# Starting credits for the bank-release semaphores in the merge, output-projection and MLP loops

A Trainium2 kernel in raw Bass, reviewed for correctness before it was run.

## The reference

~~~python
import jax, jax.numpy as jnp
from jax import lax
import numpy as np
D_MODEL = 1024
BATCH = 1
SEQ = 512
DEPTH = 2
D_A = D_MODEL
H_A = 4
DV_A = D_A // H_A
DK_A = DV_A // 2
QK_A = H_A * DK_A
CONV_W = 5
CHUNK = 64
D_B = D_MODEL
N_B = 64
H_B = D_B // N_B
DECAY_LORA = max(32, int(round(1.8 * D_B ** 0.5 / 32)) * 32)
AAA_LORA = max(32, int(round(1.8 * D_B ** 0.5 / 32)) * 32)
GATE_LORA = max(32, int(round(0.6 * D_B ** 0.8 / 32)) * 32)
D_FF = 4 * D_MODEL
RW_SIZES = (D_B, D_B, D_B, DECAY_LORA, DECAY_LORA, AAA_LORA, AAA_LORA, GATE_LORA)
N_RW = sum(RW_SIZES)
IN_SIZES = (2 * QK_A, D_A, D_A, 4 * H_A, N_RW, D_MODEL, D_MODEL)
N_IN = sum(IN_SIZES)
LN_EPS = 1e-5
MH_EPS = 1e-5
GN_EPS = 64e-5
NORM_EPS = 1e-12
kernel_name = 'bidir_mlstm_rwkv7_gated_hybrid_deepnorm_adaln'
def layer_norm(x, g, b, eps=LN_EPS):
    xf = x.astype(jnp.float32)
    mu = jnp.mean(xf, -1, keepdims=True)
    var = jnp.mean(jnp.square(xf - mu), -1, keepdims=True)
    return ((xf - mu) * lax.rsqrt(var + eps) * g + b).astype(x.dtype)
def head_norm(x, eps):
    x = x.astype(jnp.float32)
    mu = jnp.mean(x, -1, keepdims=True)
    var = jnp.mean(jnp.square(x - mu), -1, keepdims=True)
    return (x - mu) * lax.rsqrt(var + eps)
def split_cols(z, sizes):
    out, start = [], 0
    for s in sizes:
        out.append(z[..., start:start + s])
        start += s
    return out
def token_shift(z, mu_prev, mu_next):
    z_prev = jnp.pad(z[:, :-1], ((0, 0), (1, 0), (0, 0)))
    z_next = jnp.pad(z[:, 1:], ((0, 0), (0, 1), (0, 0)))
    return z + mu_prev * (z_prev - z) + mu_next * (z_next - z)
def centred_dwconv(x, w, b):
    pad = w.shape[0] // 2
    y = lax.conv_general_dilated(x, w[:, None, :].astype(x.dtype), window_strides=(1,),
                                 padding=[(pad, pad)], dimension_numbers=('NWC', 'WIO', 'NWC'),
                                 feature_group_count=x.shape[-1])
    return y + b
def mlstm_chunkwise(q, k, v, ig, lf):
    B, T, H, DK = q.shape
    DV = v.shape[-1]
    NC = T // CHUNK
    ch = lambda t: t.reshape(B, NC, CHUNK, H, t.shape[-1]).transpose(1, 0, 3, 2, 4)
    chg = lambda t: t.reshape(B, NC, CHUNK, H).transpose(1, 0, 3, 2)
    tril = jnp.tril(jnp.ones((CHUNK, CHUNK), dtype=bool))
    def step(carry, inp):
        C, n, m = carry
        q_c, k_c, v_c, i_c, f_c = inp
        g = jnp.cumsum(f_c, axis=-1)
        d_log = jnp.where(tril, g[..., :, None] - g[..., None, :] + i_c[..., None, :], -jnp.inf)
        m_inter = g + m[..., None]
        m_j = jnp.maximum(jnp.max(d_log, -1), m_inter)
        s = jnp.einsum('bhld,bhsd->bhls', q_c, k_c) * jnp.exp(d_log - m_j[..., None])
        inter = jnp.exp(m_inter - m_j)
        num = jnp.einsum('bhls,bhsv->bhlv', s, v_c) + inter[..., None] * jnp.einsum('bhld,bhdv->bhlv', q_c, C)
        den = jnp.sum(s, -1) + inter * jnp.einsum('bhld,bhd->bhl', q_c, n)
        h = num / jnp.maximum(jnp.abs(den), jnp.exp(-m_j))[..., None]
        g_last = g[..., -1]
        log_w = g_last[..., None] - g + i_c
        m_new = jnp.maximum(g_last + m, jnp.max(log_w, -1))
        keep = jnp.exp(g_last + m - m_new)
        w_tok = jnp.exp(log_w - m_new[..., None])
        C = keep[..., None, None] * C + jnp.einsum('bhs,bhsd,bhsv->bhdv', w_tok, k_c, v_c)
        n = keep[..., None] * n + jnp.einsum('bhs,bhsd->bhd', w_tok, k_c)
        return (C, n, m_new), h
    init = (jnp.zeros((B, H, DK, DV), jnp.float32), jnp.zeros((B, H, DK), jnp.float32),
            jnp.full((B, H), -jnp.inf, jnp.float32))
    _, hs = lax.scan(step, init, (ch(q), ch(k), ch(v), chg(ig), chg(lf)))
    return hs.transpose(1, 0, 3, 2, 4).reshape(B, T, H, DV)
def mlstm_branch(qk, v, o, gates, conv_w, conv_b, ig_b, fg_b, norm_g):
    B, T, _ = v.shape
    qk = jax.nn.silu(centred_dwconv(qk, conv_w, conv_b)).astype(jnp.float32)
    q = qk[..., :QK_A].reshape(B, T, H_A, DK_A)
    k = qk[..., QK_A:].reshape(B, T, H_A, DK_A) * (DK_A ** -0.5)
    vh = v.astype(jnp.float32).reshape(B, T, H_A, DV_A)
    gates = gates.astype(jnp.float32).reshape(B, T, 2, 2, H_A)
    ig = gates[:, :, :, 0] + ig_b
    lf = jax.nn.log_sigmoid(gates[:, :, :, 1] + fg_b)
    h_fwd = mlstm_chunkwise(q, k, vh, ig[:, :, 0], lf[:, :, 0])
    rev = lambda t: jnp.flip(t, axis=1)
    h_bwd = rev(mlstm_chunkwise(rev(q), rev(k), rev(vh), rev(ig[:, :, 1]), rev(lf[:, :, 1])))
    hn = head_norm(h_fwd + h_bwd, MH_EPS).reshape(B, T, D_A) * norm_g
    return (jax.nn.sigmoid(o) * hn).astype(v.dtype)
def rwkv_scan(r, k, v, kk, decay, a, k_a, reverse):
    def step(S, inp):
        r_t, k_t, v_t, kk_t, w_t, a_t = inp
        k_mod = k_t * (1.0 + (a_t - 1.0) * k_a)
        s_kk = jnp.einsum('bhij,bhj->bhi', S, kk_t)
        S = (S * w_t[:, :, None, :] - s_kk[..., None] * (kk_t * a_t)[:, :, None, :]
             + v_t[..., None] * k_mod[:, :, None, :])
        return S, jnp.einsum('bhij,bhj->bhi', S, r_t)
    S0 = jnp.zeros(r.shape[1:] + (r.shape[-1],), jnp.float32)
    _, y = lax.scan(step, S0, (r, k, v, kk, decay, a), reverse=reverse)
    return y
def rwkv_branch(z, mu, w0, w_up, a0, a_up, g_up, k_k, k_a, r_k, gn_g, gn_b):
    B, T, _ = z.shape
    z = token_shift(z, mu[0], mu[1])
    r, k, v, wd_f, wd_b, ad_f, ad_b, gd = split_cols(z, RW_SIZES)
    wd = jnp.stack([wd_f, wd_b])
    ad = jnp.stack([ad_f, ad_b])
    w = -jax.nn.softplus(-(w0[:, None, None, :] + jnp.einsum('dbtr,drc->dbtc', jnp.tanh(wd), w_up))) - 0.5
    decay = jnp.exp(-jnp.exp(w.astype(jnp.float32)))
    a = jax.nn.sigmoid(a0[:, None, None, :] + jnp.einsum('dbtr,drc->dbtc', ad, a_up))
    g = jax.nn.sigmoid(gd) @ g_up
    heads = lambda t: t.reshape(t.shape[:-1] + (H_B, N_B))
    kk = heads(k * k_k).astype(jnp.float32)
    kk = kk / jnp.maximum(jnp.linalg.norm(kk, axis=-1, keepdims=True), NORM_EPS)
    tm = lambda t: jnp.moveaxis(heads(t).astype(jnp.float32), 1, 0)
    r_t, k_t, v_t, kk_t = tm(r), tm(k), tm(v), jnp.moveaxis(kk, 1, 0)
    k_a_h = k_a.reshape(H_B, N_B)
    y_f = rwkv_scan(r_t, k_t, v_t, kk_t, tm(decay[0]), tm(a[0]), k_a_h, False)
    y_b = rwkv_scan(r_t, k_t, v_t, kk_t, tm(decay[1]), tm(a[1]), k_a_h, True)
    y = head_norm(jnp.moveaxis(y_f + y_b, 0, 1), GN_EPS) * gn_g.reshape(H_B, N_B) + gn_b.reshape(H_B, N_B)
    k_sum = k * (2.0 + (a[0] + a[1] - 2.0) * k_a)
    bonus = jnp.sum(heads(r) * heads(k_sum) * r_k, -1, keepdims=True) * heads(v)
    return ((y + bonus).reshape(B, T, D_B) * g).astype(z.dtype)
def setup_inputs(seed: int = 0) -> dict:
    key = jax.random.key(seed)
    ks = iter(jax.random.split(key, 40))
    nrm = lambda shape, s: jax.random.normal(next(ks), shape, jnp.float32) * s
    beta = (8.0 * DEPTH) ** -0.25
    D = D_MODEL
    return {
        'x': nrm((BATCH, SEQ, D), 1.0),
        'c': nrm((BATCH, D), 1.0),
        'ln0_g': 1.0 + nrm((D,), 0.02),
        'ln0_b': nrm((D,), 0.02),
        'ada_w': nrm((DEPTH, D, 6 * D), 0.1 * D ** -0.5),
        'ada_b': nrm((DEPTH, 6 * D), 0.02),
        'w_in': nrm((DEPTH, D, N_IN), D ** -0.5),
        'mlstm_conv_w': nrm((DEPTH, CONV_W, 2 * QK_A), CONV_W ** -0.5),
        'mlstm_conv_b': nrm((DEPTH, 2 * QK_A), 0.02),
        'mlstm_ig_b': nrm((DEPTH, 2, H_A), 0.1),
        'mlstm_fg_b': jnp.linspace(3.0, 6.0, H_A)[None, None, :] + nrm((DEPTH, 2, H_A), 0.1),
        'mlstm_norm_g': 1.0 + nrm((DEPTH, D_A), 0.02),
        'rwkv_mu': jax.random.uniform(next(ks), (DEPTH, 2, N_RW), jnp.float32, 0.0, 0.5),
        'rwkv_w0': jnp.linspace(-6.5, -1.5, D_B)[None, None, :] + nrm((DEPTH, 2, D_B), 0.1),
        'rwkv_w_up': nrm((DEPTH, 2, DECAY_LORA, D_B), 0.5 * DECAY_LORA ** -0.5),
        'rwkv_a0': nrm((DEPTH, 2, D_B), 0.1),
        'rwkv_a_up': nrm((DEPTH, 2, AAA_LORA, D_B), 0.5 * AAA_LORA ** -0.5),
        'rwkv_g_up': nrm((DEPTH, GATE_LORA, D_B), GATE_LORA ** -0.5),
        'rwkv_k_k': 0.85 + nrm((DEPTH, D_B), 0.02),
        'rwkv_k_a': 1.0 + nrm((DEPTH, D_B), 0.02),
        'rwkv_r_k': nrm((DEPTH, H_B, N_B), 0.1),
        'rwkv_gn_g': 1.0 + nrm((DEPTH, D_B), 0.02),
        'rwkv_gn_b': nrm((DEPTH, D_B), 0.02),
        'w_branch_a': nrm((DEPTH, D_A, D), beta * D_A ** -0.5),
        'w_branch_b': nrm((DEPTH, D_B, D), beta * D_B ** -0.5),
        'w_out': nrm((DEPTH, D, D), beta * D ** -0.5),
        'ln1_g': 1.0 + nrm((DEPTH, D), 0.02),
        'ln1_b': nrm((DEPTH, D), 0.02),
        'mlp_w1': nrm((DEPTH, D, D_FF), beta * D ** -0.5),
        'mlp_b1': nrm((DEPTH, D_FF), 0.02),
        'mlp_w2': nrm((DEPTH, D_FF, D), beta * D_FF ** -0.5),
        'mlp_b2': nrm((DEPTH, D), 0.02),
        'ln2_g': 1.0 + nrm((DEPTH, D), 0.02),
        'ln2_b': nrm((DEPTH, D), 0.02),
    }
def reference(x, c, ln0_g, ln0_b, ada_w, ada_b, w_in, mlstm_conv_w, mlstm_conv_b, mlstm_ig_b,
              mlstm_fg_b, mlstm_norm_g, rwkv_mu, rwkv_w0, rwkv_w_up, rwkv_a0, rwkv_a_up, rwkv_g_up,
              rwkv_k_k, rwkv_k_a, rwkv_r_k, rwkv_gn_g, rwkv_gn_b, w_branch_a, w_branch_b, w_out,
              ln1_g, ln1_b, mlp_w1, mlp_b1, mlp_w2, mlp_b2, ln2_g, ln2_b):
    alpha = (2.0 * DEPTH) ** 0.25
    h = layer_norm(x, ln0_g, ln0_b)
    cond = jax.nn.silu(c)
    for l in range(DEPTH):
        sh1, sc1, gt1, sh2, sc2, gt2 = jnp.split(cond @ ada_w[l] + ada_b[l], 6, axis=-1)
        u = h * (1.0 + sc1[:, None]) + sh1[:, None]
        qk, v_a, o_a, gates_a, z_b, gate_a, gate_b = split_cols(u @ w_in[l], IN_SIZES)
        y_a = mlstm_branch(qk, v_a, o_a, gates_a, mlstm_conv_w[l], mlstm_conv_b[l],
                           mlstm_ig_b[l], mlstm_fg_b[l], mlstm_norm_g[l])
        y_b = rwkv_branch(z_b, rwkv_mu[l], rwkv_w0[l], rwkv_w_up[l], rwkv_a0[l], rwkv_a_up[l],
                          rwkv_g_up[l], rwkv_k_k[l], rwkv_k_a[l], rwkv_r_k[l], rwkv_gn_g[l], rwkv_gn_b[l])
        merged = (jax.nn.sigmoid(gate_a) * (y_a @ w_branch_a[l])
                  + jax.nn.sigmoid(gate_b) * (y_b @ w_branch_b[l]))
        h = layer_norm(alpha * h + (1.0 + gt1[:, None]) * (merged @ w_out[l]), ln1_g[l], ln1_b[l])
        u = h * (1.0 + sc2[:, None]) + sh2[:, None]
        f = jnp.square(jax.nn.relu(u @ mlp_w1[l] + mlp_b1[l])) @ mlp_w2[l] + mlp_b2[l]
        h = layer_norm(alpha * h + (1.0 + gt2[:, None]) * f, ln2_g[l], ln2_b[l])
    return h
_drawn_inputs = setup_inputs
def setup_inputs(seed=0):
    import zlib
    import numpy as np
    out = dict(_drawn_inputs(seed))
    spreads = {}
    factors = {'ln0_g': 2.764,
     'ln0_b': 2.732,
     'ada_b': 4.589,
     'mlstm_conv_b': 8.0,
     'mlstm_ig_b': 34.903,
     'mlstm_norm_g': 64.0,
     'rwkv_w_up': 8.0,
     'rwkv_a0': 8.0,
     'rwkv_a_up': 5.045,
     'rwkv_k_k': 64.0,
     'rwkv_k_a': 8.0,
     'rwkv_r_k': 3.144,
     'rwkv_gn_g': 64.0,
     'rwkv_gn_b': 64.0,
     'mlp_b1': 7.909,
     'mlp_b2': 2.875}
    for name, (base, spread) in spreads.items():
        noise = np.random.default_rng([zlib.crc32(name.encode()), seed]).standard_normal(out[name].shape)
        drawn = base * np.exp(spread * noise) if base else spread * noise
        out[name] = __import__('jax').numpy.asarray(drawn.astype(out[name].dtype))
    for name, factor in factors.items():
        out[name] = (out[name] * factor).astype(out[name].dtype)
    return out
~~~

## The kernel before

This version passed the check below.

Parts that the change does not touch are left out, as marked.

~~~python
from contextlib import ExitStack
import numpy as np
import concourse.bass as bass
from concourse import mybir
ALU = mybir.AluOpType
ACT = mybir.ActivationFunctionType
F32 = mybir.dt.float32
BF16 = mybir.dt.bfloat16
ds = bass.ds
P = 128
D = 1024
T = 512
DEPTH = 2
KT = D // P
NT = T // P
HA = 4
DK = 128
DV = 256
FF = 4 * D
FT = FF // P
C = 64
NC = T // C
HP = 8
LORA = 64
GLORA = 160
N_RW = 3 * D + 4 * LORA + GLORA
QK0, V0, O0, G0, Z0 = 0, D, 2 * D, 3 * D, 3 * D + 16
GA0 = Z0 + N_RW
GB0 = GA0 + D
WD0, AD0, GD0 = Z0 + 3 * D, Z0 + 3 * D + 128, Z0 + 3 * D + 256
ALPHA = (2.0 * DEPTH) ** 0.25
DECAY = float(np.exp(-0.5))
LEVELS = 6
BIG = 1e30
# ... lines 35 to 37 left out
COL = {**B0, **{k: 128 + v for k, v in B1.items()}, "ada_b": 256}
CI, CBD, CG, CL, CR, CC = 0, 128, 256, 640, 640 + 12 * 128, 640 + 12 * 128 + 1024
NCONST = CC + 256
# ... lines 41 to 63 left out
def encoder(nc, a, consts, out):
    ctx = ExitStack()
    with ctx:
        def sb(name, shape, dt=F32):
            return ctx.enter_context(nc.sbuf_tensor(name, shape, dt))
# ... lines 69 to 89 left out
        NA = 28100
        arena = sb("arena", [P, NA])
        ps = ctx.enter_context(nc.psum_tensor("ps", [P, 8, 512], F32))
# ... lines 93 to 146 left out
        AQ = [cv(NC, 192) for _ in range(2)]
        G1 = [cv(NC, 192) for _ in range(2)]
        G3 = [cv(NC, 192) for _ in range(2)]
        XT = [cv(NC, P) for _ in range(2)]
# ... lines 151 to 182 left out
        def S(name):
            if name not in sems:
                sems[name] = ctx.enter_context(nc.semaphore(name))
            return sems[name]
        arrived = [ctx.enter_context(nc.semaphore(f"arrived{j}")) for j in range(2)]
        opened = [ctx.enter_context(nc.semaphore(f"opened{j}")) for j in range(2)]
        cleared = [
            "ld_w0", "ld_w1", "ld_w2", "ld_w3", "ld_par", "ld_x", "st_out",
            "p_tr", "v_tr", "p_mm0", "p_mm1", "p_mm2", "p_mm3", "ev0", "ev1", "ev2", "ev3",
            "p_mean", "v_cen", "a_sq", "p_var", "a_std", "v_rstd", "v_nrm", "v_out",
            "g_set", "v_set", "a_set", "v_u",
            "a_c0", "v_s1", "v_s2", "a_act", "v_gate", "a_gate",
# ... lines 195 to 207 left out
        def meet(e):
            e.sem_inc(arrived[0], 1)
            e.wait_ge(opened[0], 1)
            e.sem_inc(arrived[1], 1)
            e.wait_ge(opened[1], 1)
        def meet_sp(e):
# ... lines 214 to 216 left out
            e.sem_clear(opened[1])
            e.sem_inc(opened[0], 1)
            e.wait_ge(arrived[1], 4)
            e.sem_clear(arrived[1])
            e.sem_clear(opened[0])
            e.sem_inc(opened[1], 1)
        block = ctx.enter_context(nc.Block())
        w_in, w_a, w_b, w_o = a["w_in"], a["w_branch_a"], a["w_branch_b"], a["w_out"]
        def ln_pe(p):
            for t in range(KT):
# ... lines 227 to 232 left out
        def ln_act(s, b):
# ... lines 234 to 238 left out
            for t in range(KT):
                s.wait_ge(S("v_nrm"), t + 1)
                s.activation(hT[:, t, :], hT[:, t, :], ACT.Identity, bias=b(t)).then_inc(S("v_out"), 1)
            s.wait_ge(S("v_out"), KT)
        def ln_dve(v, g):
            v.wait_ge(S("p_mean"), 1)
# ... lines 245 to 254 left out
        def modulate(v, first):
            for t in range(KT):
                v.tensor_scalar(uT[:, t, :], hT[:, t, :], mod[:, first + 8 + t, :], mod[:, first + t, :],
                                ALU.mult, ALU.add).then_inc(S("v_u"), 1)
        def load_w(e, slot, src, col, n=P):
            e.dma_start(wt[:, slot, :, 0:n], src.rearrange("(k p) n -> p k n", p=P)[:, :, ds(col, n)])\
             .then_inc(S(f"ld_w{slot}"), 16)
# ... lines 262 to 290 left out
        def _(e):
# ... lines 292 to 298 left out
            with e.Fori(0, DEPTH) as l:
# ... lines 300 to 328 left out
                par(B1["ln2_b"], 1, vec(a["ln2_b"][l]))
                par(B1["b1"], 1, vec(a["mlp_b1"][l]), 32)
                par(0, 2, vec(a["ada_b"][l]), 48)
                for j, n in enumerate(("mlstm_ig_b", "mlstm_fg_b")):
                    for d in range(2):
                        e.dma_start(gbias[32 * d:32 * d + 4, j:j + 1], a[n][l][d].rearrange("(h o) -> h o", o=1))\
                         .then_inc(S("ld_par"), 16)
                ada = a["ada_w"][l].rearrange("(k p) n -> p k n", p=P)
                for s in range(2):
                    e.dma_start(adaw[:, s, :, :], ada[:, :, 512 * s:512 * s + 512]).then_inc(S(f"ld_w{s}"), 16)
                with e.Fori(0, 5) as i:
                    for s in range(2):
                        e.wait_ge(S(f"p_mm{s}"), i + 1)
                        e.dma_start(adaw[:, s, :, :], ada[:, :, ds((2 * i + 2 + s) * 512, 512)])\
                         .then_inc(S(f"ld_w{s}"), 16)
                e.wait_ge(S("ld_w0"), 96)
                meet_sp(e)
                for s, (col, n) in enumerate(((WD0, P), (AD0, P), (GD0, P), (GD0 + P, 32))):
                    load_w(e, s, w_in[l], col, n)
                e.dma_start(wg16, w_in[l].rearrange("(k p) n -> p k n", p=P)[:, :, G0:G0 + 16]).then_inc(S("ld_v"), 16)
                meet_sp(e)
                with e.Fori(0, HA) as h:
                    load_w(e, 0, w_in[l], QK0 + h * DK)
                    load_w(e, 1, w_in[l], QK0 + 512 + h * DK)
                    e.dma_start(wv, w_in[l].rearrange("(k p) n -> p k n", p=P)[:, :, ds(V0 + h * DV, DV)])\
                     .then_inc(S("ld_v"), 16)
                    load_w(e, 2, w_in[l], O0 + h * DV)
                    load_w(e, 3, w_in[l], O0 + P + h * DV)
                    meet_sp(e)
                def rw_loads(hp):
                    for s in range(3):
                        load_w(e, s, w_in[l], Z0 + s * D + hp * P)
                    for j, n in enumerate(("rwkv_w_up", "rwkv_a_up")):
                        e.dma_start(wup[:, j, :], a[n][l].rearrange("d r c -> (d r) c")[:, ds(hp * P, P)])\
                         .then_inc(S("ld_up"), 16)
                    e.dma_start(gup, a["rwkv_g_up"][l][0:P, ds(hp * P, P)]).then_inc(S("ld_up"), 16)
                    e.dma_start(gup2, a["rwkv_g_up"][l][P:GLORA, ds(hp * P, P)]).then_inc(S("ld_up"), 16)
                rw_loads(0)
                meet_sp(e)
                meet_sp(e)
                with e.Fori(1, HP) as hp:
                    rw_loads(hp)
                    meet_sp(e)
                    meet_sp(e)
                meet_sp(e)
                meet_sp(e)
                def merge_loads(n):
                    load_w(e, 0, w_in[l], GA0 + n * P)
                    load_w(e, 1, w_a[l], n * P)
                    load_w(e, 2, w_in[l], GB0 + n * P)
                    load_w(e, 3, w_b[l], n * P)
                def stream(n_iter, col, src):
                    for s in range(4):
                        load_w(e, s, src(s), col(0, s))
                    with e.Fori(1, n_iter) as i:
                        for s in range(4):
                            e.wait_ge(S(f"p_mm{s}"), i)
                            load_w(e, s, src(s), col(i, s))
                    for s in range(4):
                        e.wait_ge(S(f"ld_w{s}"), 16 * n_iter)
                merge_src = [w_in[l], w_a[l], w_in[l], w_b[l]]
                merge_col = [GA0, 0, GB0, 0]
                stream(KT, lambda i, s: merge_col[s] + i * P, lambda s: merge_src[s])
                meet_sp(e)
                stream(2, lambda i, s: i * 512 + s * P, lambda s: w_o[l])
                meet_sp(e)
                meet_sp(e)
                stream(8, lambda i, s: i * 512 + s * P, lambda s: a["mlp_w1"][l])
                meet_sp(e)
                stream(8, lambda i, s: i * P, lambda s: a["mlp_w2"][l][s * D:(s + 1) * D, :])
                meet_sp(e)
                meet_sp(e)
            for t in range(NT):
                e.wait_ge(S("v_tr"), 2 * t + 2)
                e.dma_start(out[0, t * P:(t + 1) * P, :], xtok[:, t, :]).then_inc(S("st_out"), 16)
            e.wait_ge(S("st_out"), 16 * NT)
        @block.tensor
        def _(p):
            p.wait_ge(S("v_set"), 5)
            p.wait_ge(S("ld_par"), 64)
            p.transpose(ps[:, 7, 0:24], prow[0:24, 0, :], ident[0:24, 0:24]).then_inc(S("p_tr"), 1)
            p.wait_ge(S("ld_x"), 16)
            for t in range(KT):
                if t >= 4:
                    p.wait_ge(S("v_tr"), t - 2)
                for q in range(NT):
                    mm = p.transpose(ps[:, t % 4, q * P:(q + 1) * P], xtok[:, q, t * P:(t + 1) * P], ident[:, :])
                mm.then_inc(S("p_tr"), 1)
            p.wait_ge(S("v_tr"), KT + 1)
            ln_pe(p)
            meet(p)
            with p.Fori(0, DEPTH) as l:
                p.wait_ge(S("ld_par"), 16 * 27)
                for b in range(3):
                    n = P if b < 2 else 48
                    mm = p.transpose(ps[:, b, 0:n], prow[0:n, b, :], ident[0:n, 0:n])
                mm.then_inc(S("p_tr"), 1)
# ... lines 426 to 566 left out
                                                  ident[:, :] if k == 0 else Xm[:, c, :], start=True, stop=True)
                                mm.then_inc(S("p_T"), 1)
                            elif k >= 1:
                                p.wait_ge(S("v_R"), 2 * k + q + 1)
                                if k == 1:
                                    p.wait_ge(S("g_Y"), 4 * q + 4)
                                else:
                                    p.wait_ge(S("a_Y"), 2 * (k - 2) + q + 1)
                                for c in cs:
                                    p_c = slice((c % 4) * P, (c % 4 + 1) * P)
                                    if k < LEVELS - 1:
                                        p.matmul(ps[:, 3 * q + 1, p_c], XT[d][:, c, :], Rm[:, c, :], start=True, stop=True)
                                    mm = p.matmul(ps[:, 3 * q + 2, p_c], Rm[:, c, :], XT[d][:, c, :], start=True, stop=True)
                                mm.then_inc(S("p_XY"), 1)
                        if has_chain:
                            cd = 1 - d
                            i, ph = n // 3, n % 3
                            c = i if cd == 0 else NC - 1 - i
                            S_in = Sst[:, (i + 1) % 2, :]
                            if ph == 0:
                                if i >= 1:
                                    p.wait_ge(S("v_S"), i)
                                mm = p.matmul(ps[:, 6, 0:P], G3[cd][:, c, 0:P], Vt[cd][:, c, :], start=True, stop=i == 0)
                                if i:
                                    mm = p.matmul(ps[:, 6, 0:P], AQ[cd][:, c, 0:P], S_in, start=False, stop=True)
                                mm.then_inc(S("p_Z"), 1)
                            elif ph == 1:
                                p.wait_ge(S("a_Z"), i + 1)
                                if i:
                                    p.wait_ge(S("a_y"), i)
                                p.matmul(ps[:, 7, 0:P], XT[cd][:, c, :], Zs, start=True, stop=True).then_inc(S("p_U"), 1)
                            else:
                                p.wait_ge(S("v_U"), i + 1)
                                if i < NC - 1:
                                    p.matmul(ps[:, 6, P:2 * P], Ktk[cd][:, c, :], Vt[cd][:, c, :], start=True, stop=False)
                                    p.matmul(ps[:, 6, P:2 * P], Bt[cd][:, c, :], Us, start=False, stop=True)\
                                     .then_inc(S("p_S"), 1)
                                if i:
                                    p.matmul(ps[:, 7, P:P + C], S_in, AQ[cd][:, c, P:P + C], start=True, stop=False)
                                p.matmul(ps[:, 7, P:P + C], Us, G1[cd][:, c, P:P + C], start=i == 0, stop=False)
                                p.matmul(ps[:, 7, P:P + C], Vt[cd][:, c, :], G3[cd][:, c, P:P + C], start=False, stop=True)\
                                 .then_inc(S("p_Y"), 1)
                rw_regions(p, half, meet)
                with p.Fori(0, KT) as n:
                    for s, x in enumerate((uT, yA, uT, yB)):
                        p.wait_ge(S(f"ld_w{s}"), 16 * n + 16)
                        p.wait_ge(S(f"ev{s}"), n)
                        dense(p, s, s, x).then_inc(S(f"p_mm{s}"), 1)
                meet(p)
                with p.Fori(0, 2) as n:
                    for s in range(4):
                        p.wait_ge(S(f"ld_w{s}"), 16 * n + 16)
                        p.wait_ge(S(f"ev{s}"), n)
                        dense(p, s, s, merged).then_inc(S(f"p_mm{s}"), 1)
                meet(p)
                ln_pe(p)
                meet(p)
                p.wait_ge(S("v_u"), KT)
                with p.Fori(0, 8) as n:
                    for s in range(4):
                        p.wait_ge(S(f"ld_w{s}"), 16 * n + 16)
                        p.wait_ge(S(f"ev{s}"), n)
                        dense(p, s, s, uT).then_inc(S(f"p_mm{s}"), 1)
                meet(p)
                with p.Fori(0, 8) as n:
                    for s in range(4):
                        p.wait_ge(S(f"ld_w{s}"), 16 * n + 16)
                        if s == 0:
                            p.wait_ge(S("ev0"), n)
                        for k in range(KT):
                            mm = p.matmul(ps[:, 0, :], wt[:, s, k, :], ff[:, s * KT + k, :], start=s == 0 and k == 0,
                                          stop=s == 3 and k == KT - 1)
                        mm.then_inc(S(f"p_mm{s}"), 1)
                meet(p)
                ln_pe(p)
                meet(p)
            for t in range(NT):
                for q in range(2):
                    b = 2 * t + q
                    if b >= 4:
                        p.wait_ge(S("v_tr"), b - 3)
                    for c in range(4):
                        mm = p.transpose(ps[:, b % 4, c * P:(c + 1) * P], hT[:, 4 * q + c, t * P:(t + 1) * P], ident[:, :])
                    mm.then_inc(S("p_tr"), 1)
        @block.scalar
        def _(s):
            s.wait_ge(S("v_set"), 7)
            s.wait_ge(S("v_tr"), KT + 1)
            s.activation(cond[:, 0:8, :], lncol[:, 16:24, :], ACT.Sigmoid).then_inc(S("a_set"), 1)
            ln_act(s, lambda t: lncol[:, 8 + t, :])
            meet(s)
            with s.Fori(0, DEPTH) as l:
                meet(s)
                for j, (x, n) in enumerate(((tw, P), (ad, P), (gd, P), (gd2, 32))):
                    s.wait_ge(S("p_mm0"), j + 1)
                    s.activation(x[0:n, :], ps[0:n, j, :], ACT.Identity, scale=mix0[0:n, 24 + j, :]).then_inc(S("a_c0"), 1)
                for j in range(2):
                    s.wait_ge(S("p_mm1"), j + 1)
                    s.activation(gx[:, j, :], ps[0:64, 4 + j, :], ACT.Identity, bias=gbias[:, j:j + 1]).then_inc(S("a_gate"), 1)
                s.wait_ge(S("a_gate"), 2)
                s.activation(gx[:, 2, :], gx[:, 1, :], ACT.Abs).then_inc(S("a_gate"), 1)
                s.wait_ge(S("a_gate"), 3)
                s.activation(gx[:, 3, :], gx[:, 2, :], ACT.Exp, scale=-1.0).then_inc(S("a_gate"), 1)
                s.wait_ge(S("a_gate"), 4)
                s.activation(gx[:, 4, :], gx[:, 3, :], ACT.Ln, bias=1.0).then_inc(S("a_gate"), 1)
                s.wait_ge(S("v_s2"), 4)
                s.activation(tw[:, :], tw[:, :], ACT.Tanh).then_inc(S("a_act"), 1)
                s.activation(gd[:, :], gd[:, :], ACT.Sigmoid).then_inc(S("a_act"), 1)
                s.activation(gd2[:, :], gd2[:, :], ACT.Sigmoid).then_inc(S("a_act"), 1)
                s.wait_ge(S("p_tr"), 1)
                s.activation(acol.rearrange("p a b -> p (a b)"), ps[:, 6, 0:256], ACT.Copy).then_inc(S("a_act"), 1)
                s.wait_ge(S("a_act"), 4)
                meet(s)
                with s.Fori(0, HA) as h:
                    for j in range(2):
# ... lines 682 to 742 left out
                        s.activation(Ep, Lc, ACT.Exp, scale=-DECAY).then_inc(S("a_exp"), 1)
                        s.activation(En, Lc, ACT.Exp, scale=DECAY).then_inc(S("a_exp"), 1)
                        s.wait_ge(S("g_Lx"), 1)
                        if d == 0:
                            s.wait_ge(S("v_kk"), 1)
                        else:
                            s.wait_ge(S("p_bon"), 1)
                        s.activation(Ex, Lx, ACT.Exp, scale=-DECAY).then_inc(S("a_exp"), 1)
                        dst = [Bt[d], Ktk[d]] + [Vt[0]] * (d == 0)
                        for j, z in enumerate(dst):
                            for q in range(2):
                                n = 2 * j + q
                                s.wait_ge(S("p_bt"), n + 1)
                                s.activation(z[:, 4 * q:4 * q + 4, :].rearrange("p a b -> p (a b)"), ps[:, (NC + n) % 6, :],
                                             ACT.Copy).then_inc(S("a_bt"), 1)
                    for n in range(24):
                        if has_inv:
                            k, ph, q = n // 4, n // 2 % 2, n % 2
                            if ph == 1 and k >= 1:
                                s.wait_ge(S("p_XY"), 2 * (k - 1) + q + 1)
                                if k < LEVELS - 1:
                                    s.activation(Xm[:, 4 * q:4 * q + 4, :].rearrange("p a b -> p (a b)"), ps[:, 3 * q + 1, :],
                                                 ACT.Copy).then_inc(S("a_X"), 1)
                                s.activation(XT[d][:, 4 * q:4 * q + 4, :].rearrange("p a b -> p (a b)"), ps[:, 3 * q + 2, :],
                                             ACT.Copy).then_inc(S("a_Y"), 1)
                        if has_chain:
                            cd = 1 - d
                            i, ph = n // 3, n % 3
                            c = i if cd == 0 else NC - 1 - i
                            if ph == 0:
                                s.wait_ge(S("p_Z"), i + 1)
                                if i:
                                    s.wait_ge(S("p_U"), i)
                                s.activation(Zs, ps[:, 6, 0:P], ACT.Copy).then_inc(S("a_Z"), 1)
                            elif ph == 2 and cd == 0:
                                s.wait_ge(S("p_Y"), i + 1)
                                if i == 0 and post:
                                    s.wait_ge(S("v_py"), 1)
                                s.activation(yf[:, c * C:(c + 1) * C], ps[:, 7, P:P + C], ACT.Copy).then_inc(S("a_y"), 1)
                    if has_chain and d == 1:
                        s.wait_ge(S("a_y"), NC)
                    elif has_inv:
                        s.wait_ge(S("a_Y"), 2 * (LEVELS - 1))
                    elif has_chain:
                        s.wait_ge(S("a_Z"), NC)
                rw_regions(s, half, meet)
                with s.Fori(0, KT) as n:
                    for j in range(2):
                        s.wait_ge(S(f"p_mm{2 * j}"), n + 1)
                        s.wait_ge(S(f"v_out"), n)
                        s.activation(sga[:, j, :], ps[:, 2 * j, :], ACT.Sigmoid).then_inc(S(f"ev{2 * j}"), 1)
                meet(s)
                meet(s)
                ln_act(s, lambda t: pcol[:, COL["ln1_b"] + t, :])
                meet(s)
                with s.Fori(0, 8) as n:
                    for j in range(4):
                        s.wait_ge(S(f"p_mm{j}"), n + 1)
                        s.activation(ff[:, 4 * n + j, :], ps[:, j, :], ACT.Relu, bias=pcol[:, COL["b1"] + 4 * n + j, :])\
                         .then_inc(S(f"ev{j}"), 1)
                meet(s)
                meet(s)
                ln_act(s, lambda t: pcol[:, COL["ln2_b"] + t, :])
                meet(s)
        @block.gpsimd
        def _(g):
            meet(g)
            with g.Fori(0, DEPTH) as l:
                meet(g)
                g.memset(wgp, 0.0).then_inc(S("g_set"), 1)
                g.wait_ge(S("g_set"), 1)
                g.wait_ge(S("ld_v"), 16)
                for d in range(2):
                    for j in range(2):
                        g.tensor_copy(wgp[:, :, j, 32 * d:32 * d + 4], wg16[:, :, 8 * d + 4 * j:8 * d + 4 * j + 4])\
                         .then_inc(S("g_set"), 1)
                meet(g)
                with g.Fori(0, HA) as h:
                    meet(g)
                def half(d, has_inv, has_chain, post, first, hp):
                    if first:
                        g.memset(AQ[0], 0.0).then_inc(S("g_dend"), 1)
                        g.memset(AQ[1], 0.0).then_inc(S("g_dend"), 1)
                        g.memset(Bz, 0.0).then_inc(S("g_dend"), 1)
                        g.memset(Kz, 0.0).then_inc(S("g_dend"), 1)
                        g.memset(Vz, 0.0).then_inc(S("g_dend"), 1)
                    if not has_inv:
                        return
                    if d == 0:
                        g.wait_ge(S("v_s2"), 3)
                        if first:
                            g.wait_ge(S("g_dend"), 5)
                        for z in range(2):
                            if z:
                                g.wait_ge(S("g_vz"), 1)
                            g.tensor_copy(Vz[64 * z:64 * z + 64, :, 64 * z:64 * z + 64],
                                          vr[64 * z:64 * z + 64, :].rearrange("p (c t) -> p c t", c=NC)).then_inc(S("g_vz"), 1)
                        g.wait_ge(S("g_vz"), 2)
                    g.wait_ge(S("v_L"), 1)
                    g.wait_ge(S("a_lw"), 1)
                    g.tensor_tensor(Lx, Lc, sw, ALU.subtract).then_inc(S("g_Lx"), 1)
                    if d == 1:
                        g.tensor_copy(Vt[1], Vt[0]).then_inc(S("g_vb"), 1)
                    for c in range(4):
                        g.wait_ge(S("v_g"), 2 * c + 1)
                        for c2 in range(2 * c, 2 * c + 2):
                            g.tensor_tensor(G1[d][:, c2, 0:P], G1[d][:, c2, 0:P], ident[:, :], ALU.add)\
                             .then_inc(S("g_in"), 1)
                    if d == 0:
                        g.wait_ge(S("p_bt"), 6)
                    for q in range(2):
                        g.wait_ge(S("g_in"), 4 * q + 4)
                        for c in range(4 * q, 4 * q + 4):
                            g.tensor_tensor(XT[d][:, c, :], G1[d][:, c, 0:P], maskL[1 - d][0], ALU.mult)\
                             .then_inc(S("g_Y"), 1)
                    g.wait_ge(S("g_Y"), NC)
                rw_regions(g, half, meet)
                for _ in range(3):
                    meet(g)
                with g.Fori(0, 8) as n:
                    for j in range(4):
                        g.wait_ge(S(f"ev{j}"), n + 1)
                        g.tensor_tensor(ff[:, 4 * n + j, :], ff[:, 4 * n + j, :], ff[:, 4 * n + j, :], ALU.mult)\
                         .then_inc(S("g_set"), 1)
                g.wait_ge(S("g_set"), 32)
                for _ in range(3):
                    meet(g)
        @block.vector
        def _(v):
            v.memset(ones[:, :], 1.0).then_inc(S("v_set"), 1)
            v.memset(gbias[:, :], 0.0).then_inc(S("v_set"), 1)
            v.memset(eps[:, 0:1], 1e-5).then_inc(S("v_set"), 1)
            v.wait_ge(S("ld_par"), 64)
            v.tensor_copy(ident[:, :], craw[:, CI:CI + P]).then_inc(S("v_set"), 1)
            v.tensor_copy(bd[:, :], craw[:, CBD:CBD + P]).then_inc(S("v_set"), 1)
            v.tensor_copy(mask[:, :], craw[:, CG:NCONST]).then_inc(S("v_set"), 1)
            v.memset(eps[:, 1:2], 64e-5).then_inc(S("v_set"), 1)
            v.wait_ge(S("p_tr"), 1)
            v.tensor_copy(lncol[:, :, 0], ps[:, 7, 0:24]).then_inc(S("v_tr"), 1)
            for t in range(KT):
                v.wait_ge(S("p_tr"), t + 2)
                v.tensor_copy(hT[:, t, :], ps[:, t % 4, :]).then_inc(S("v_tr"), 1)
            v.wait_ge(S("v_tr"), KT + 1)
            ln_dve(v, lambda t: lncol[:, t, :])
            v.wait_ge(S("a_set"), 1)
            v.tensor_tensor(cond[:, 8:16, :], cond[:, 0:8, :], lncol[:, 16:24, :], ALU.mult).then_inc(S("v_set"), 1)
            v.wait_ge(S("v_set"), 8)
            meet(v)
            with v.Fori(0, DEPTH) as l:
                v.memset(prow[96:128, 1, :], 0.0).then_inc(S("v_set"), 1)
                v.wait_ge(S("p_tr"), 1)
                for b in range(3):
                    n = P if b < 2 else 48
                    v.tensor_copy(pcol[:, b * P:b * P + n, 0], ps[:, b, 0:n]).then_inc(S("v_tr"), 1)
                v.wait_ge(S("v_tr"), 3)
                cmu = COL["mup"]
                v.tensor_tensor(mix0[:, 0:24, 0], pcol[:, cmu:cmu + 24, 0], pcol[:, cmu + 24:cmu + 48, 0], ALU.add).then_inc(S("v_gate"), 1)
                lo_ = COL["mup_lo"]
                v.tensor_tensor(mix0[:, 24:27, 0], pcol[:, lo_:lo_ + 3, 0], pcol[:, lo_ + 3:lo_ + 6, 0], ALU.add).then_inc(S("v_gate"), 1)
                v.tensor_tensor(mix0[:, 27:28, 0], pcol[:, lo_ + 6:lo_ + 7, 0], pcol[:, lo_ + 7:lo_ + 8, 0], ALU.add).then_inc(S("v_gate"), 1)
                v.tensor_scalar(ka1[:, :, 0], pcol[:, COL["k_a"]:COL["k_a"] + 8, 0], -1.0, 1.0, ALU.mult, ALU.add).then_inc(S("v_gate"), 1)
                v.wait_ge(S("v_gate"), 3)
                v.tensor_scalar(mix0[:, :, 0], mix0[:, :, 0], -1.0, 1.0, ALU.mult, ALU.add).then_inc(S("v_gate"), 1)
                v.wait_ge(S("p_mm0"), 6)
                v.wait_ge(S("p_mm1"), 6)
                v.tensor_tensor(mod[:, :, 0], ps[:, 3, 0:48], pcol[:, 256:304, 0], ALU.add).then_inc(S("v_gate"), 1)
                v.wait_ge(S("v_gate"), 6)
                for o in (8, 16, 32, 40):
# ... lines 911 to 937 left out
                with v.Fori(0, HA) as h:
# ... lines 939 to 999 left out
                    for c in range(2):
                        v.tensor_tensor(yA[:, 2 * h + c, :], hs[:, c, :], so[:, c, :], ALU.mult).then_inc(S("v_out"), 1)
                    v.wait_ge(S("v_out"), 2)
                    meet(v)
                def half(d, has_inv, has_chain, post, first, hp):
# ... lines 1005 to 1054 left out
                    if has_inv:
# ... lines 1056 to 1071 left out
                        for b in range(NC):
                            v.wait_ge(S("p_g"), b + 1)
                            G = G1[d] if b % 2 == 0 else G3[d]
# ... lines 1075 to 1078 left out
                    for n in range(24):
                        if has_inv:
                            k, ph, q = n // 4, n // 2 % 2, n % 2
                            if ph == 0:
                                v.wait_ge(S("p_T"), 2 * k + q + 1)
                                if k >= 2:
                                    v.wait_ge(S("p_XY"), 2 * (k - 2) + q + 1)
                                if k == 0:
                                    v.wait_ge(S("v_bd"), 7)
                                R = Xm if k == 0 else Rm
                                v.tensor_tensor(R[:, 4 * q:4 * q + 4, :], ps[:, 3 * q, :].rearrange("p (c x) -> p c x", c=4),
                                                maskL[d][k].rearrange("p (o x) -> p o x", o=1).broadcast_to([P, 4, P]), ALU.mult)\
                                 .then_inc(S("v_R"), 1)
                        if has_chain:
                            cd = 1 - d
                            i, ph = n // 3, n % 3
                            c = i if cd == 0 else NC - 1 - i
                            S_in, S_out = Sst[:, (i + 1) % 2, :], Sst[:, i % 2, :]
                            if ph == 1:
                                if i and i < NC - 1:
                                    v.tensor_scalar(Sd, S_in, dend[cd][:, c:c + 1], None, ALU.mult).then_inc(S("v_Sd"), 1)
                                v.wait_ge(S("p_U"), i + 1)
                                if i:
                                    v.wait_ge(S("p_Y"), i)
                                v.tensor_copy(Us, ps[:, 7, 0:P]).then_inc(S("v_U"), 1)
                            elif ph == 2:
                                if i < NC - 1:
                                    v.wait_ge(S("p_S"), i + 1)
                                    if i:
                                        v.wait_ge(S("v_Sd"), i)
                                        v.scalar_tensor_tensor(S_out, ps[:, 6, P:2 * P], dend[cd][:, c:c + 1], Sd, ALU.mult, ALU.add)\
                                         .then_inc(S("v_S"), 1)
                                    else:
                                        v.tensor_scalar(S_out, ps[:, 6, P:2 * P], dend[cd][:, c:c + 1], None, ALU.mult).then_inc(S("v_S"), 1)
                                    v.wait_ge(S("v_S"), i + 1)
                                if cd == 1:
                                    v.wait_ge(S("p_Y"), i + 1)
                                    v.tensor_tensor(ysum[:, c * C:(c + 1) * C], yf[:, c * C:(c + 1) * C], ps[:, 7, P:P + C], ALU.add)\
                                     .then_inc(S("a_y"), 1)
                    if has_chain and d == 0:
                        v.wait_ge(S("a_y"), NC)
                    elif has_chain:
                        v.wait_ge(S("v_U"), NC)
                    elif has_inv:
                        v.wait_ge(S("v_R"), 2 * LEVELS)
                rw_regions(v, half, meet)
                with v.Fori(0, KT) as n:
                    v.wait_ge(S("v_out"), n)
                    for j in range(2):
                        v.wait_ge(S(f"ev{2 * j}"), n + 1)
                        v.wait_ge(S(f"p_mm{2 * j + 1}"), n + 1)
                        v.tensor_tensor(pa_[:, j, :], ps[:, 2 * j + 1, :], sga[:, j, :], ALU.mult).then_inc(S(f"ev{2 * j + 1}"), 1)
                    v.wait_ge(S("ev1"), n + 1)
                    v.wait_ge(S("ev3"), n + 1)
                    v.tensor_tensor(merged[:, n, :], pa_[:, 0, :], pa_[:, 1, :], ALU.add).then_inc(S("v_out"), 1)
                v.wait_ge(S("v_out"), KT)
                meet(v)
                scale_h(v)
                with v.Fori(0, 2) as n:
                    for j in range(4):
                        v.wait_ge(S(f"p_mm{j}"), n + 1)
                        v.scalar_tensor_tensor(hT[:, 4 * n + j, :], ps[:, j, :], mod[:, 16 + 4 * n + j, :], hT[:, 4 * n + j, :],
                                               ALU.mult, ALU.add).then_inc(S(f"ev{j}"), 1)
                for j in range(4):
                    v.wait_ge(S(f"ev{j}"), 2)
                meet(v)
                ln_dve(v, lambda t: pcol[:, COL["ln1_g"] + t, :])
                meet(v)
                modulate(v, 24)
                meet(v)
                scale_h(v)
                with v.Fori(0, 8) as n:
                    v.wait_ge(S("p_mm3"), n + 1)
                    v.tensor_scalar(fr[:, 0, :], ps[:, 0, :], pcol[:, COL["b2"] + n, :], mod[:, 40 + n, :], ALU.add, ALU.mult)\
                     .then_inc(S("ev0"), 1)
                    v.wait_ge(S("ev0"), n + 1)
                    v.tensor_tensor(hT[:, n, :], hT[:, n, :], fr[:, 0, :], ALU.add).then_inc(S("v_out"), 1)
                    v.wait_ge(S("v_out"), n + 1)
                meet(v)
                ln_dve(v, lambda t: pcol[:, COL["ln2_g"] + t, :])
                meet(v)
            for b in range(2 * NT):
                v.wait_ge(S("p_tr"), b + 1)
                v.tensor_copy(xtok[:, b // 2, (b % 2) * 512:(b % 2 + 1) * 512], ps[:, b % 4, :]).then_inc(S("v_tr"), 1)
def kernel(**inputs):
    import concourse.bacc as _bacc
    from concourse.bass_utils import run_bass_kernel_spmd as _run
    nc = _bacc.Bacc("TRN2", target_bir_lowering=False, num_devices=1)
    arrays, args = {}, {}
    for name, x in inputs.items():
        x = np.ascontiguousarray(x)
        arrays[f"in_{name}"] = x
        args[name] = nc.dram_tensor(f"in_{name}", x.shape, mybir.dt.from_np(x.dtype), kind="ExternalInput").ap()
    arrays["in_consts"] = constants()
    consts = nc.dram_tensor("in_consts", (P, NCONST), F32, kind="ExternalInput").ap()
    out = nc.dram_tensor("out_h", (1, T, D), F32, kind="ExternalOutput").ap()
    encoder(nc, args, consts, out)
    r = _run(nc, [arrays], core_ids=[0])
    return r.results[0]["out_h"]
~~~

## The change

The streamed matmul loops after the RWKV regions hand PSUM banks back from the reading engine to the tensor engine through `ev0` to `ev3`, and the merge loop returns its staging buffers through `v_out`. The change gives each of these semaphores an explicit credit of one at the start of its phase, posted with `sem_inc` by the engine that later increments it. Every wait in those phases moves up by one, so the first trip waits for a real credit instead of for zero. An unused helper, `merge_loads`, is removed from the load engine's code.

~~~diff
--- before.py
+++ after.py
@@ -371,13 +371,8 @@
                     meet_sp(e)
                     meet_sp(e)
                 meet_sp(e)
                 meet_sp(e)
-                def merge_loads(n):
-                    load_w(e, 0, w_in[l], GA0 + n * P)
-                    load_w(e, 1, w_a[l], n * P)
-                    load_w(e, 2, w_in[l], GB0 + n * P)
-                    load_w(e, 3, w_b[l], n * P)
                 def stream(n_iter, col, src):
                     for s in range(4):
                         load_w(e, s, src(s), col(0, s))
                     with e.Fori(1, n_iter) as i:
@@ -609,31 +604,31 @@
                 rw_regions(p, half, meet)
                 with p.Fori(0, KT) as n:
                     for s, x in enumerate((uT, yA, uT, yB)):
                         p.wait_ge(S(f"ld_w{s}"), 16 * n + 16)
-                        p.wait_ge(S(f"ev{s}"), n)
+                        p.wait_ge(S(f"ev{s}"), n + 1)
                         dense(p, s, s, x).then_inc(S(f"p_mm{s}"), 1)
                 meet(p)
                 with p.Fori(0, 2) as n:
                     for s in range(4):
                         p.wait_ge(S(f"ld_w{s}"), 16 * n + 16)
-                        p.wait_ge(S(f"ev{s}"), n)
+                        p.wait_ge(S(f"ev{s}"), n + 1)
                         dense(p, s, s, merged).then_inc(S(f"p_mm{s}"), 1)
                 meet(p)
                 ln_pe(p)
                 meet(p)
                 p.wait_ge(S("v_u"), KT)
                 with p.Fori(0, 8) as n:
                     for s in range(4):
                         p.wait_ge(S(f"ld_w{s}"), 16 * n + 16)
-                        p.wait_ge(S(f"ev{s}"), n)
+                        p.wait_ge(S(f"ev{s}"), n + 1)
                         dense(p, s, s, uT).then_inc(S(f"p_mm{s}"), 1)
                 meet(p)
                 with p.Fori(0, 8) as n:
                     for s in range(4):
                         p.wait_ge(S(f"ld_w{s}"), 16 * n + 16)
                         if s == 0:
-                            p.wait_ge(S("ev0"), n)
+                            p.wait_ge(S("ev0"), n + 1)
                         for k in range(KT):
                             mm = p.matmul(ps[:, 0, :], wt[:, s, k, :], ff[:, s * KT + k, :], start=s == 0 and k == 0,
                                           stop=s == 3 and k == KT - 1)
                         mm.then_inc(S(f"p_mm{s}"), 1)
@@ -785,17 +780,21 @@
                         s.wait_ge(S("a_Y"), 2 * (LEVELS - 1))
                     elif has_chain:
                         s.wait_ge(S("a_Z"), NC)
                 rw_regions(s, half, meet)
+                for j in range(2):
+                    s.sem_inc(S(f"ev{2 * j}"), 1)
                 with s.Fori(0, KT) as n:
                     for j in range(2):
                         s.wait_ge(S(f"p_mm{2 * j}"), n + 1)
-                        s.wait_ge(S(f"v_out"), n)
+                        s.wait_ge(S("v_out"), n + 1)
                         s.activation(sga[:, j, :], ps[:, 2 * j, :], ACT.Sigmoid).then_inc(S(f"ev{2 * j}"), 1)
                 meet(s)
                 meet(s)
                 ln_act(s, lambda t: pcol[:, COL["ln1_b"] + t, :])
                 meet(s)
+                for j in range(4):
+                    s.sem_inc(S(f"ev{j}"), 1)
                 with s.Fori(0, 8) as n:
                     for j in range(4):
                         s.wait_ge(S(f"p_mm{j}"), n + 1)
                         s.activation(ff[:, 4 * n + j, :], ps[:, j, :], ACT.Relu, bias=pcol[:, COL["b1"] + 4 * n + j, :])\
@@ -860,9 +859,9 @@
                 for _ in range(3):
                     meet(g)
                 with g.Fori(0, 8) as n:
                     for j in range(4):
-                        g.wait_ge(S(f"ev{j}"), n + 1)
+                        g.wait_ge(S(f"ev{j}"), n + 2)
                         g.tensor_tensor(ff[:, 4 * n + j, :], ff[:, 4 * n + j, :], ff[:, 4 * n + j, :], ALU.mult)\
                          .then_inc(S("g_set"), 1)
                 g.wait_ge(S("g_set"), 32)
                 for _ in range(3):
@@ -1121,38 +1120,44 @@
                         v.wait_ge(S("v_U"), NC)
                     elif has_inv:
                         v.wait_ge(S("v_R"), 2 * LEVELS)
                 rw_regions(v, half, meet)
+                v.sem_inc(S("v_out"), 1)
+                for j in range(2):
+                    v.sem_inc(S(f"ev{2 * j + 1}"), 1)
                 with v.Fori(0, KT) as n:
-                    v.wait_ge(S("v_out"), n)
+                    v.wait_ge(S("v_out"), n + 1)
                     for j in range(2):
-                        v.wait_ge(S(f"ev{2 * j}"), n + 1)
+                        v.wait_ge(S(f"ev{2 * j}"), n + 2)
                         v.wait_ge(S(f"p_mm{2 * j + 1}"), n + 1)
                         v.tensor_tensor(pa_[:, j, :], ps[:, 2 * j + 1, :], sga[:, j, :], ALU.mult).then_inc(S(f"ev{2 * j + 1}"), 1)
-                    v.wait_ge(S("ev1"), n + 1)
-                    v.wait_ge(S("ev3"), n + 1)
+                    v.wait_ge(S("ev1"), n + 2)
+                    v.wait_ge(S("ev3"), n + 2)
                     v.tensor_tensor(merged[:, n, :], pa_[:, 0, :], pa_[:, 1, :], ALU.add).then_inc(S("v_out"), 1)
-                v.wait_ge(S("v_out"), KT)
+                v.wait_ge(S("v_out"), KT + 1)
                 meet(v)
                 scale_h(v)
+                for j in range(4):
+                    v.sem_inc(S(f"ev{j}"), 1)
                 with v.Fori(0, 2) as n:
                     for j in range(4):
                         v.wait_ge(S(f"p_mm{j}"), n + 1)
                         v.scalar_tensor_tensor(hT[:, 4 * n + j, :], ps[:, j, :], mod[:, 16 + 4 * n + j, :], hT[:, 4 * n + j, :],
                                                ALU.mult, ALU.add).then_inc(S(f"ev{j}"), 1)
                 for j in range(4):
-                    v.wait_ge(S(f"ev{j}"), 2)
+                    v.wait_ge(S(f"ev{j}"), 3)
                 meet(v)
                 ln_dve(v, lambda t: pcol[:, COL["ln1_g"] + t, :])
                 meet(v)
                 modulate(v, 24)
                 meet(v)
                 scale_h(v)
+                v.sem_inc(S("ev0"), 1)
                 with v.Fori(0, 8) as n:
                     v.wait_ge(S("p_mm3"), n + 1)
                     v.tensor_scalar(fr[:, 0, :], ps[:, 0, :], pcol[:, COL["b2"] + n, :], mod[:, 40 + n, :], ALU.add, ALU.mult)\
                      .then_inc(S("ev0"), 1)
-                    v.wait_ge(S("ev0"), n + 1)
+                    v.wait_ge(S("ev0"), n + 2)
                     v.tensor_tensor(hT[:, n, :], hT[:, n, :], fr[:, 0, :], ALU.add).then_inc(S("v_out"), 1)
                     v.wait_ge(S("v_out"), n + 1)
                 meet(v)
                 ln_dve(v, lambda t: pcol[:, COL["ln2_g"] + t, :])
~~~

## The check

The check is the build for the chip, then a run in the instruction-level simulator with its race detector on. The run must end, and the outputs must be finite and agree with the reference within bounds. The ways it can end:

A. it passes
B. a data race: two accesses to the same memory (SBUF, PSUM or DRAM) that nothing orders, a PSUM bank conflict among them
C. a semaphore race: a wait that different increments can meet, or an increment or clear that is not ordered with a wait and can change what the wait sees
D. deadlock or hang: instructions wait on each other for ever, whether the build finds the cycle, the simulator stops, or the run times out
E. NaN or inf turns up in an output or on the way
F. wrong values: finite, but they differ from the reference by more than the check allows
G. a read of memory that was never written or still holds another tile's data, or an access out of bounds
H. the build refuses the kernel: no space, an operand or instruction that the hardware rules do not allow, or a check of the builder such as low-precision accumulation
I. the chip stops the program with an error

## The review, before the run

The main risk is count arithmetic: a wait that was not shifted, a credit that was not posted, or a credit posted where a clear can wipe it.

**Placement against the clears.** `ev0`–`ev3` are visible in `cleared`. `v_out` is there too. The sync engine's visible lines post `opened[0]` and then `opened[1]`. An engine leaves `meet` only on `opened[1]`, so a credit posted after `meet` should follow the clear. The clear itself is in lines left out, but the earlier version needed it as well.

After `rw_regions`, the tensor, scalar, vector, gpsimd and sync engines each have six meets. The sync engine's 2 + 14 + 2 earlier meets pair with the halves. `rw_regions` therefore appears to end with its own meet, which puts the first credits in a fresh region.

**Merge loop, 8 trips.**
- The scalar engine credits `ev0` and `ev2`; the vector engine credits `v_out`, `ev1` and `ev3`.
- PE trip n waits `ev{s}` at n + 1. Trip 0 takes the credit, and trip 1 needs 2, which is the credit plus the first evacuation of that bank.
- The scalar engine waits `v_out` at n + 1, so `sga` is overwritten only after the n-th merged add.
- The vector engine waits `ev{2j}` at n + 2 (credit plus n + 1 sigmoids). It waits `ev1` and `ev3` at n + 2 before reading `pa_`.
- The last wait is `KT + 1` = 9, equal to 1 + 8. No wait demands its own future increment.

**Output projection, 2 trips.** The vector engine credits all four after `scale_h`. PE waits 1 then 2, and the closing wait is 3 = 1 + 2. The credit does not depend on PE, so there is no cycle.

**First MLP matmul, 8 trips.** The scalar engine credits all four after its third meet. PE waits `v_u`, then n + 1. Gpsimd squares `ff` only after `ev{j}` reaches n + 2, which means the n-th Relu has finished. An unshifted n + 1 here would have raced; it was shifted. At n = 7 gpsimd waits for 9, so every scalar increment is drained before the next clear.

**Second MLP matmul, 8 trips.** Only `ev0` is used, and only `ev0` is credited. PE waits n + 1 at `s == 0`. The vector engine waits n + 2 before reading `fr`. Its `v_out` count has no credit and keeps its n + 1 wait, which is right because this is a new region.

**Semaphore races.** In each phase a given semaphore is incremented by one engine only. The credit precedes the first data increment. For `ev*`, that increment follows a `p_mm*` wait, and the matmul behind it waited for the credit. For `v_out`, the vector engine itself waits for 1 first. No threshold can be met by either of two unordered increments.

The Trainium skill's PSUM page warns that a sequencer increment does not signal completion of earlier engine work. Here the credit signals no completion, because the preceding meet has already freed the banks. All later releases remain attached to the reading instruction.

**PSUM banks.** Bank s is rewritten only after its previous reader's increment, exactly as before. Two engines never share a bank at once.

**Weight slots.** `stream` waits on `p_mm{s}` and `ld_w{s}`, which carry no credit and are unchanged.

**Build.** `sem_inc` is already called on these engines by `meet`, and `n + 1` wait expressions already exist. `merge_loads` has no caller in the remaining sync code. Operands, shapes, initialisation and arithmetic are untouched.

**Least trusted place.** The credits after `rw_regions` and the hidden body of `scale_h` deserve the least trust. An increment of `ev*` inside `scale_h` would upset the count, but it would also have broken the earlier n-based waits.

A 92%, B 2%, C 2%, D 2%, E 0.3%, F 0.7%, G 0.3%, H 0.5%, I 0.2%

Forecast: A

## The result

The version passed the check.

## Which parts matter

Each of these was run through the same check:

- the change without its part at lines 619 to 628 (from `p.wait_ge(S(f"ev{s}"), n)`) of the kernel before: failed with a data race ("PsumBankConflict: PSUM bank conflict (core 0): PE WRITE(ps) and the earlier DVE READ(ps) both use PSUM bank 0, partitions 0-31, and nothing orders them: the earlier instruction is DVE instruction #1351 and engine PE is only synchronized with DVE instructions through #1350. Two engines may not access one 2048-byte PSUM bank within the same 32-partition quadrant at the same time, reads included and whether or not their bytes overlap (here partitions 0-127 on DVE and 0-127 on PE): the bank is one single-ported RAM per partition and the hardware does not arb")
- the change without its part at lines 864 to 1137 (from `g.wait_ge(S(f"ev{j}"), n + 1)`) of the kernel before: deadlocked ("DeadlockException: Deadlock detected! / simulate(): machine quiescent with 39 timeline(s) still parked — deadlock: /   core 0 I-2414: parked on DeviceAcquire { device: Engine { engine: PE, component: WAIT_STAGE }, role: OTHER, parts: DeviceParts { mask: 65535, mode: 0 } }")
- the change without its part at lines 1143 to 1154 (from `v.wait_ge(S(f"ev{j}"), 2)`) of the kernel before: failed with a semaphore race ("SemaphoreRace: SP (I-536) clears semaphore 117:ev0 from 3 to 0 but is not ordered after these increments of it, which may then land after it: /   DVE (I-4919) (incremented it to 3)")

## Why

In each phase the credited semaphores start with a credit of one, and every wait on them in that phase rises by one. Trip n therefore still waits for the same data increments as before. That holds only if credits and waits move together.

**Bank release on PE.** In the output projection the vector engine posts `v.sem_inc(S(f"ev{j}"), 1)` and PE waits `p.wait_ge(S(f"ev{s}"), n + 1)`. On trip 0 the credit meets the wait. On trip 1 PE needs 2, the credit plus the increment on trip 0's `scalar_tensor_tensor`. With an unshifted `n`, trip 1 needs 1 and the credit alone meets it. PE then writes bank 0 while the vector engine may still be reading it.

The run without the part at lines 619 to 628 failed in this way: "PE WRITE(ps) and the earlier DVE READ(ps) both use PSUM bank 0". That part holds both the projection wait and the first MLP wait. A vector read of bank 0 fits the projection, since the scalar engine evacuates the first MLP loop.

**Credits posted at all.** In the merge loop PE stands at `p.wait_ge(S(f"ev{s}"), n + 1)` before `dense`, which carries the `p_mm` increment. The vector engine stands at `v.wait_ge(S(f"p_mm{2 * j + 1}"), n + 1)` before the `tensor_tensor` that increments `ev1`. On trip 0, at s = 1, PE waits for `ev1` to reach 1. Without the credit, only that `tensor_tensor` could raise it, and the vector engine waits for `p_mm1`, which PE has not yet incremented.

The scalar engine is stuck as well. After `p_mm0` it waits `s.wait_ge(S("v_out"), n + 1)`, and without its credit `v_out` rises in this loop only with the merged add.

The run without the part at lines 864 to 1137 deadlocked, and the instruction printed is parked on PE's "WAIT_STAGE". Leaving it out removes the vector engine's merge credits and shifted merge waits, the projection credits and the gpsimd shift together. The code accounts for the deadlock already in the merge loop.

**Counts before the clear.** The projection ends with `v.wait_ge(S(f"ev{j}"), 3)`, one credit plus two trips. With 2, the vector engine can reach `meet` while its last increment is still in flight. The run without the part at lines 1143 to 1154 says so: SP "clears semaphore 117:ev0 from 3 to 0 but is not ordered after these increments of it". The 3 confirms the count. That part also holds the `ev0` credit and the `n + 2` wait of the second MLP loop; the failure came earlier, so neither was tested alone.

**First MLP loop.** The scalar engine goes from its loop straight to `meet(s)`. What drains its Relus is `g.wait_ge(S(f"ev{j}"), n + 2)`, which reaches 9 = 1 + 8 on trip 7. By the code, `n + 1` would let gpsimd square an `ff` row before its Relu finished, and would leave the last increment unordered before the clear. Not run by itself.

**Merge end.** `v.wait_ge(S("v_out"), KT + 1)` is 9, one credit and eight adds. The last add follows the `ev1` and `ev3` waits at n + 2, so the banks are free before the projection's credits are posted.

**Not settled.** The clears of the `cleared` semaphores, the end of `rw_regions` and the body of `scale_h` are in lines left out. The pass shows that they are compatible with the credits. The merge shift on PE, the scalar engine's `v_out` shift and PE's shift in the second MLP loop were not run with only that part left out. Removing `merge_loads` has no visible effect, since no call to it is printed.

## On a chip

The credits are sequencer increments; the Trainium skill's PSUM page says that such an increment does not show that earlier engine work has completed, so on a chip they depend on the waits before each `meet` having already drained the bank readers. Nothing shown reports a run on a chip, and the waits in the lines left out cannot be checked here for that.

## The review in hindsight

The forecast was right. What decided it was the loop-by-loop recount: credit plus trips against the last wait, giving 9 for the merge, 3 for the projection and 9 for gpsimd in the first MLP loop. The run without lines 1143 to 1154 fails on the 3; the other two fail on an unshifted loop wait and on missing credits. The review also saw that gpsimd's wait is the one that drains the scalar engine before the clear.

One step was thin: "the preceding meet has already freed the banks". A `meet` begins with `e.sem_inc(arrived[0], 1)`, which does not by itself drain an engine. The lines that free the banks are waits ahead of it, such as `v.wait_ge(S("v_out"), KT + 1)`, and the review did not name them at that point.

For the projection's closing wait it gave the sum "3 = 1 + 2" but not the cost of a 2. That cost is a clear which is not ordered after the last increment, as the run showed.

## What to carry to other kernels

When a semaphore gains a starting credit, list every wait on it on every engine between the credit and the semaphore's next clear and raise each by the credit, including closing waits after the loop; waits in other phases stay as they are. A loop wait left low can let a bank be rewritten while it is still being read, a credit left out can deadlock the first trip, and a closing wait left low can let a clear race the last increment. Check that the credit comes after the clear of its phase and that real waits have drained the previous readers, because a sequencer increment does not prove completion.
